# A change to a kernel

A Trainium2 kernel in raw Bass. Each change is traced through the code before it is run; then its result is given, and at the end why.

## The inputs

From the reference program:

~~~python
D_MODEL = 2048
BATCH = 1
SEQ = 512
DEPTH = 1
CHUNK = 64
MIX_WIDTH = D_MODEL
SSM_WIDTH = MIX_WIDTH // 2
POOL_WIDTH = MIX_WIDTH - SSM_WIDTH
SSM_GROUP = 16
SSM_GROUPS = SSM_WIDTH // SSM_GROUP
SSM_STATE = 64
POOL_WINDOWS = (2, 4, 8, 16)
POOL_GROUPS = len(POOL_WINDOWS)
POOL_GROUP = POOL_WIDTH // POOL_GROUPS
D_FF = ((8 * D_MODEL // 3 + 255) // 256) * 256
EPS = 1e-6
DT_MIN = 1e-3
DT_MAX = 1e-1
kernel_name = "hybrid_s5_multiscale_pool_block"
_drawn_inputs = setup_inputs
def setup_inputs(seed: int = 0) -> dict:
    key = jax.random.key(seed)
    ks = jax.random.split(key, 24)
    f32 = jnp.float32
    nrm = lambda k, shape, s: jax.random.normal(k, shape, f32) * s
    gain = lambda k, shape: 1.0 + 0.02 * jax.random.normal(k, shape, f32)
    G, P, H = SSM_GROUPS, SSM_STATE, SSM_GROUP
    lam_im0 = jnp.pi * jnp.arange(P, dtype=f32)
    return {
        "x": jax.random.normal(ks[0], (BATCH, SEQ, D_MODEL), f32),
        "norm_mix": gain(ks[1], (DEPTH, D_MODEL)),
        "w_in": nrm(ks[2], (DEPTH, D_MODEL, MIX_WIDTH), D_MODEL ** -0.5),
        "lambda_re": -0.5 + 0.01 * jax.random.normal(ks[3], (DEPTH, G, P), f32),
        "lambda_im": lam_im0 + 0.01 * jax.random.normal(ks[4], (DEPTH, G, P), f32),
        "log_step": jax.random.uniform(ks[5], (DEPTH, G), f32, math.log(DT_MIN), math.log(DT_MAX)),
        "b_re": nrm(ks[6], (DEPTH, G, P, H), (2.0 * H) ** -0.5),
        "b_im": nrm(ks[7], (DEPTH, G, P, H), (2.0 * H) ** -0.5),
        "c_re": nrm(ks[8], (DEPTH, G, H, P), (2.0 * P) ** -0.5),
        "c_im": nrm(ks[9], (DEPTH, G, H, P), (2.0 * P) ** -0.5),
        "d_skip": nrm(ks[10], (DEPTH, G, H), 1.0),
        "w_glu": nrm(ks[11], (DEPTH, SSM_WIDTH, SSM_WIDTH), SSM_WIDTH ** -0.5),
        "b_glu": nrm(ks[12], (DEPTH, SSM_WIDTH), 0.01),
        "w_pool": nrm(ks[13], (DEPTH, POOL_GROUPS, POOL_GROUP, POOL_GROUP), POOL_GROUP ** -0.5),
        "b_pool": nrm(ks[14], (DEPTH, POOL_GROUPS, POOL_GROUP), 0.01),
        "pool_scale": gain(ks[15], (DEPTH, POOL_WIDTH)),
        "w_out": nrm(ks[16], (DEPTH, MIX_WIDTH, D_MODEL), MIX_WIDTH ** -0.5),
        "norm_ffn": gain(ks[17], (DEPTH, D_MODEL)),
        "w_gate": nrm(ks[18], (DEPTH, D_MODEL, D_FF), D_MODEL ** -0.5),
        "w_up": nrm(ks[19], (DEPTH, D_MODEL, D_FF), D_MODEL ** -0.5),
        "w_down": nrm(ks[20], (DEPTH, D_FF, D_MODEL), D_FF ** -0.5),
        "norm_final": gain(ks[21], (D_MODEL,)),
    }
def setup_inputs(seed=0):
    import zlib
    import numpy as np
    out = dict(_drawn_inputs(seed))
    spreads = {}
    factors = {'norm_mix': 4.434,
     'lambda_re': 64.0,
     'lambda_im': 31.0,
     'log_step': 31.904,
     'b_re': 43.608,
     'b_im': 44.04,
     'c_re': 43.84,
     'c_im': 43.552,
     'b_glu': 186.409,
     'b_pool': 8.0,
     'pool_scale': 5.025,
     'norm_ffn': 12.511,
     'norm_final': 21.157}
    for name, (base, spread) in spreads.items():
        noise = np.random.default_rng([zlib.crc32(name.encode()), seed]).standard_normal(out[name].shape)
        drawn = base * np.exp(spread * noise) if base else spread * noise
        out[name] = __import__('jax').numpy.asarray(drawn.astype(out[name].dtype))
    for name, factor in factors.items():
        out[name] = (out[name] * factor).astype(out[name].dtype)
    return out
~~~

## The kernel

This version passes the check below. Parts that the changes do not touch are left out, as marked.

~~~python
import math
from contextlib import ExitStack
import concourse.bass as bass
from concourse import mybir
D_MODEL = 2048
SEQ = 512
SSM_WIDTH = 1024
GROUPS, STATE, GCH = 64, 64, 16
WINDOWS = (2, 4, 8, 16)
POOL_GROUP = 256
D_FF = ((8 * D_MODEL // 3 + 255) // 256) * 256
EPS = 1e-6
P = 128
KT = D_MODEL // P
NW = 512
CH = 8
NC = SEQ // CH
ROUNDS = 4
FG = D_FF // NW
RAW_SLOTS = 3
SPLIT_SLOTS = 3
LATE_SLOTS = 8 - SPLIT_SLOTS
def emit(nc, x, norm_mix, w_in, lambda_re, lambda_im, log_step, b_re, b_im, c_re, c_im, d_skip,
         w_glu, b_glu, w_pool, b_pool, pool_scale, w_out, norm_ffn, w_gate, w_up, w_down,
         norm_final, out):
    f32, f32r, i32 = mybir.dt.float32, mybir.dt.float32r, mybir.dt.int32
    ALU, ACT, AX = mybir.AluOpType, mybir.ActivationFunctionType, mybir.AxisListType
    mult, add, sub = ALU.mult, ALU.add, ALU.subtract
    base = (nc.sbuf_base + 63) // 64 * 64
    end = nc.sbuf_usable_end
    def at(name, shape, dt, offset):
        size = 4
        for n in shape[1:]:
            size *= n
        assert offset + size <= end, (name, offset, size, end)
        return nc.alloc_sbuf_tensor_at(name, shape, dt, offset=offset)
    KB = 1024
    R_H = base
    R_A = R_H + 64 * KB
    R_W = R_A + 32 * KB
    R_S = R_W + RAW_SLOTS * 4 * KB + SPLIT_SLOTS * 8 * KB
    H_hi = at("H_hi", [P, KT, SEQ], f32r, R_H)
    H_lo = at("H_lo", [P, KT, SEQ], f32r, R_H + 32 * KB)
    x_tok = at("x_tok", [P, 4, D_MODEL], f32, R_A)
    UG = at("UG", [P, 8, CH, NC], f32, R_A)
    V = at("V", [P, 8, CH, NC], f32, R_A + 16 * KB)
    res_tok = at("res_tok", [P, 4, D_MODEL], f32, R_A)
    raw = [at(f"raw{i}", [P, 2, NW], f32, R_W + 4 * KB * i) for i in range(RAW_SLOTS)]
    R_W2 = R_W + RAW_SLOTS * 4 * KB
    w_hi = [at(f"w_hi{i}", [P, 2, NW], f32r, R_W2 + 8 * KB * i) for i in range(SPLIT_SLOTS)]
    w_lo = [at(f"w_lo{i}", [P, 2, NW], f32r, R_W2 + 8 * KB * i + 4 * KB) for i in range(SPLIT_SLOTS)]
    top = [R_S]
    def take(name, shape, dt=f32, part=P):
        size = 4
        for n in shape:
            size *= n
        t = at(name, [part, *shape], dt, top[0])
        top[0] += (size + 31) // 32 * 32
        return t
    ident = take("ident", [P])
    ones = take("ones", [P])
    vecs = take("vecs", [P])
    rstd = take("rstd", [SEQ])
    ssq = take("ssq", [4, 4])
    rtok = take("rtok", [4])
    vtok = take("vtok", [4])
# ... lines 67 to 81 stand in the diff
    QR = [take(f"q{k}", [8, CH, GCH]) for k in ("re", "im")]
    zr = take("zr", [8, NC])
# ... lines 84 to 91 stand in the diff
    s_re = take("s_re", [8, NC + 1])
    s_im = take("s_im", [8, NC + 1])
    yt = at("yt", [64, CH, 2, P], f32, R_QT)
    tmp1024 = at("tmp1024", [P, 8, CH, GCH], f32, R_Q + 8 * KB)
    c_raw = [at(f"c_raw{k}", [P, 8, STATE], f32, R_Q + 2 * KB * k) for k in range(2)]
    b_raw = [at(f"b_raw{k}", [P, 4, 8, GCH], f32, R_QT + 2 * KB * k) for k in range(2)]
    t512 = [at(f"t512_{k}", [P, 32, GCH], f32, R_Q + 4 * KB + 2 * KB * k) for k in range(2)]
    pw = [at(f"pw{k}", [P, 4, 32], f32, R_Q + 4 * KB + 512 * k) for k in range(2)]
    pt = [at(f"pt{k}", [P, 32, 32], f32, R_A + 16 * KB + 4 * KB * k) for k in range(2)]
# ... lines 101 to 106 stand in the diff
    M_lo = at("M_lo", [P, 8, SEQ], f32r, R_T + 16 * KB)
    gsig = at("gsig", [P, 4, SEQ], f32, R_T + 32 * KB)
    pmix = at("pmix", [P, 4, SEQ], f32, R_T + 40 * KB)
    pl = [take(f"pl{k}", [CH, NC]) for k in range(2)]
    pl_s = take("pl_s", [2, CH])
    dpl = [at(f"dpl{k}", [P, CH, NC], f32, R_Q + 8 * KB + 2 * KB * k) for k in range(2)]
    dpl_s = at("dpl_s", [P, 2, CH], f32, R_Q + 12 * KB)
    F_hi = at("F_hi", [P, 4, SEQ], f32r, R_T)
    F_lo = at("F_lo", [P, 4, SEQ], f32r, R_T + 8 * KB)
    gate = at("gate", [P, 4, SEQ], f32, R_T + 16 * KB)
    fsq = at("fsq", [P, NW], f32, R_H)
# ... lines 118 to 125 stand in the diff
        def sem(name):
            return ctx.enter_context(nc.semaphore(name))
        free = [sem("half0_free"), sem("half1_free")]
        x_loaded = [sem(f"x_loaded{i}") for i in range(4)]
        raw_full = [sem(f"raw_full{i}") for i in range(RAW_SLOTS)]
        hi_done = sem("w_hi_done")
# ... lines 132 to 143 left out
        consts = sem("consts_ready")
        x_hi = sem("x_hi")
        x_lo = sem("x_lo")
        x_sq = sem("x_squares")
        trig_in = sem("trig_in")
        trig = sem("trig")
        chain = sem("dve_chain")
        gp_chain = sem("gp_chain")
        var_rdy = sem("mean_square_ready")
# ... lines 153 to 160 stand in the diff
        pooled = sem("pooled")
        pool_rdy = sem("pooled_split")
        g_rdy = sem("g_split")
        ms_rdy = sem("mixed_ssm_split")
        mp_rdy = sem("mixed_pool_split")
        silu_done = sem("silu_done")
# ... lines 167 to 174 left out
        jobs = {}
        uses = [0, 0]
        def job(name, half):
            jobs[name] = (half, uses[half], uses[half] + 1)
# ... lines 179 to 182 left out
        assert PER % RAW_SLOTS == 0 and PER % SPLIT_SLOTS == 0
        IN_COLS = (0, 1, 3, 2)
        after = {0: [("xt", 1)], 1: [("vec", 0)], 2: [("xt", 2)], 3: [("xt", 3)], 4: [("ct", 0)],
                 5: [("rms", 0)]}
        for r in range(ROUNDS):
# ... lines 188 to 191 left out
        for s, p in enumerate((P_OUT + 8, P_OUT + 16, P_OUT + 28, P_GATE)):
# ... lines 193 to 206 left out
        for number, (name, s, pairs) in enumerate(products):
# ... lines 208 to 214 left out
        aux_count = {name: n + 1 for n, name in enumerate(aux_order)}
        loop_uses = tuple(uses)
        G = jobs["gate"][0]
        LOOP = {"gate": (G, 0), "down0": (1 - G, 0), "down1": (G, 1), "down2": (1 - G, 1),
                "down3": (G, 2), "up": (1 - G, 2)}
        assert jobs["up"][0] == 1 - G
        LAST_HALF = (G, 1 - G, G, 1 - G)
        def split_slot(n):
            m = n - P_LAST
            if 0 <= m < LATE_SLOTS:
                return late[m]
            slot = (m - LATE_SLOTS if m >= 0 else n) % SPLIT_SLOTS
            return w_hi[slot], w_lo[slot]
        def slot_used(n):
            m = n - P_LAST
            if n < SPLIT_SLOTS or 0 <= m < LATE_SLOTS:
                return None
            return n - SPLIT_SLOTS + 1 - (LATE_SLOTS if m >= 0 else 0)
# ... lines 233 to 235 left out
        def wait_half(eng, name):
            half, need, _ = jobs[name]
            if need:
                eng.wait_ge(free[half], need)
            return half
        def wait_emptied(eng, name):
            half, _, then = jobs[name]
            eng.wait_ge(free[half], then)
        def wait_aux(eng, name):
            eng.wait_ge(aux_done, aux_count[name])
        def loop_free(name, i, after):
            half, nth = LOOP[name]
            return free[half], i * 3 + (loop_uses[half] + nth + after)
        def pair_src(w, rows, cols):
            return w[0, rows:rows + 2 * P, cols].rearrange("(k p) n -> p k n", p=P)
        def static_src(n):
            def cols(s):
                return slice(s * NW, (s + 1) * NW)
# ... lines 254 to 260 left out
                return w_pool[0, 2 * m:2 * m + 2, :, :].rearrange("g (k p) d -> p g k d", p=P)
            if n < P_GATE:
                s, _, m = out_pair(n)
                return pair_src(w_out, 256 * m, cols(s))
            if n < P_UP:
                return pair_src(w_gate, 256 * (n - P_GATE), cols(0))
# ... lines 267 to 272 stand in the diff
            s, a, o = 2 ** level, level_sums(sums, k, level), level_sums(sums, k, level + 1)
            if s < CH:
                step(engine.tensor_tensor(o[:, s:, :], a[:, s:, :], a[:, :CH - s, :], add))
                step(engine.tensor_tensor(o[:, 0:s, 1:], a[:, 0:s, 1:], a[:, CH - s:, :NC - 1], add))
                step(engine.tensor_copy(o[:, 0:s, 0:1], a[:, 0:s, 0:1]))
            else:
                step(engine.tensor_tensor(o[:, :, 1:], a[:, :, 1:], a[:, :, :NC - 1], add))
                step(engine.tensor_copy(o[:, :, 0:1], a[:, :, 0:1]))
            settle()
        def window_mean(engine, step, settle, sums, head, k):
            w, v, cur = WINDOWS[k // 2], V[:, k, :, :], level_sums(sums, k, levels(k))
            nj, ncol = min(w, CH), max(1, w // CH)
            for c in range(ncol):
                step(engine.tensor_tensor(head[:, c, 0:nj], cur[:, 0:nj, c], inv_n[:, c, 0:nj], mult))
            settle()
            for c in range(ncol):
                step(engine.tensor_tensor(head[:, c, 0:nj], head[:, c, 0:nj], v[:, 0:nj, c], sub))
            if engine is nc.vector:
                settle()
                step(engine.scalar_tensor_tensor(out=v, in0=cur, scalar=1.0 / w, in1=v,
                                                 op0=mult, op1=sub))
            else:
                step(engine.tensor_scalar(cur, cur, 1.0 / w, None, mult))
                settle()
                step(engine.tensor_tensor(v, cur, v, sub))
            settle()
            for c in range(ncol):
                ins = engine.tensor_copy(v[:, 0:nj, c], head[:, c, 0:nj])
                if c < ncol - 1:
                    step(ins)
# ... lines 303 to 305 left out
        def _(sp):
            def load(n, src, done=None):
                if n >= RAW_SLOTS:
                    sp.wait_ge(lo_done, n - RAW_SLOTS + 1 if done is None else done)
# ... lines 310 to 312 left out
                sp.dma_start(dst, src).then_inc(raw_full[n % RAW_SLOTS], 16)
            def load_x(s):
                for j in range(2):
                    sp.dma_start(x_tok[64 * j:64 * j + 64, :, NW * s:NW * s + NW],
                                 x[0].rearrange("(c t j) n -> j c t n", t=4, j=2)
                                 [j, :, :, NW * s:NW * s + NW]).then_inc(x_loaded[s], 16)
            def rows(v):
                return v.rearrange("o (r p) -> (o r) p", p=P)
            def load_vectors():
                for q in range(2):
                    sp.dma_start(lstep[64 * q:64 * q + 64, :, :],
                                  log_step[0].rearrange("(b q g) -> q b g", q=2, g=8)[q]
                                  .partition_broadcast(64)).then_inc(step_loaded, 16)
                for k, lam in enumerate((lambda_re, lambda_im)):
                    for b in range(4):
                        r0 = 64 + 32 * k + 8 * b
                        sp.dma_start(vec_rows[r0:r0 + 8, :].rearrange("g (q p) -> g q p", q=2),
                                      lam[0, 16 * b:16 * b + 16, :]
                                      .rearrange("(q g) p -> g q p", q=2)).then_inc(rows_loaded, 16)
                for src, r0, n in ((rows(norm_mix), 0, 16), (rows(norm_ffn), 16, 16),
                                   (rows(b_glu), 32, 8),
                                   (b_pool.rearrange("o k (r p) -> (o k r) p", p=P), 40, 8),
                                   (rows(pool_scale), 48, 8),
                                   (d_skip.rearrange("o (r g) h -> (o r) (g h)", g=8), 56, 8)):
                    sp.dma_start(vec_rows[r0:r0 + n, :], src).then_inc(rows_loaded, 16)
            def load_c():
                for k, cm in enumerate((c_re, c_im)):
                    sp.dma_start(c_raw[k][:, :, :],
                                  cm[0].rearrange("(b g) h p -> (g h) b p", g=8)).then_inc(c_loaded, 16)
            def load_b(q):
                for k, bm in enumerate((b_re, b_im)):
                    for b in range(4):
                        sp.dma_start(b_raw[k][64 * q:64 * q + 64, b, :, :],
# ... lines 346 to 352 left out
            def store_u(r):
                wait_emptied(sp, f"in{r // 2}")
                sp.dma_start(u_dram[2 * r:2 * r + 2].rearrange("b p k c -> p b k c"),
                             UG[:, 2 * r:2 * r + 2, :, :]).then_inc(u_stored, 16)
            def load_u8(r):
                sp.wait_ge(u_stored, 32 * (r // 2 + 1))
                if r:
                    wait_aux(sp, f"e{r - 1}")
                for d in range(CH):
# ... lines 362 to 369 stand in the diff
                    load_c()
                if n in (4, 5):
                    load_b(n - 4)
                for r in store_at.get(n, ()):
# ... lines 374 to 379 stand in the diff
                        sp.wait_ge(pool_rdy, 8)
                    load_x(n - (P_OUT + 6))
            with nc.sync.Fori(0, FG - 1) as i:
                for m in range(PER):
                    if m < 8:
                        src = w_gate[0, 256 * m:256 * m + 256, bass.ds(i * NW + NW, NW)]
                    elif m < 16:
# ... lines 387 to 392 left out
            for m in range(8):
                c, kp = divmod(m, 2)
                load(P_LAST + m, pair_src(w_down, (FG - 1) * NW + 256 * kp, slice(c * NW, (c + 1) * NW)))
            sp.dma_start(gfin[:, :], norm_final.partition_broadcast(P)).then_inc(gf_loaded, 16)
            for t in range(4):
                for part in range(2):
                    cs = slice(2 * NW * part, 2 * NW * (part + 1))
                    sp.wait_ge(o_rdy, 2 * t + part + 1)
                    for j in range(2):
                        sp.dma_start(out[0, 2 * t + j:SEQ:CH, cs], res_tok[64 * j:64 * j + 64, t, cs]) \
                            .then_inc(out_stored, 16)
            sp.wait_ge(out_stored, 16 * 16)
        @block.scalar
        def _(act):
            def round_hi(n, full=None, used=None):
# ... lines 408 to 411 left out
                nc.scalar.copy(split_slot(n)[0][:, :, :], raw[n % RAW_SLOTS][:, :, :]).then_inc(hi_done, 1)
            def h_tiles(kind, s):
                wait_aux(act, f"{kind}{s}")
                half = jobs[f"{kind}{s}"][0]
                for b in range(4):
                    k, tile = h_tile(kind, s, b)
                    nc.scalar.activation(H_hi[:, tile, :], ps[:, half, b, :], ACT.Copy,
                                         scale=vecs[:, k:k + 1]).then_inc(x_hi, 1)
            def square(t, rows_=x_tok, before=0):
                if before + t:
                    act.wait_ge(x_sq, before + t)
                nc.scalar.activation(sq_junk[:, :], rows_[:, t, :], ACT.Square,
                                     accum_out=ssq[:, t, 0:1]).then_inc(x_sq, 1)
# ... lines 425 to 442 left out
            nc.scalar.activation(par[:, 8, :], par[:, 6, :], ACT.Sin).then_inc(trig, 1)
            nc.scalar.activation(par[:, 9, :], par[:, 7, :], ACT.Sin).then_inc(trig, 1)
# ... lines 445 to 448 left out
            def small(kind, r):
                half = jobs[key(kind, r)][0]
                if kind == "a":
                    wait_aux(act, f"a{r}")
                    for b in range(4):
                        last = nc.scalar.copy(
# ... lines 455 to 460 stand in the diff
                    if r:
                        act.wait_ge(s_rdy, r)
                    for k, st in enumerate((s_re, s_im)):
                        last = nc.scalar.copy(st[:, :, 1:],
                                              ps[:, half, k, :].rearrange("p (g c) -> p g c", g=8))
                    last.then_inc(free[half], 1)
                elif kind == "i":
                    wait_aux(act, f"i{r}")
                    for b in range(4):
                        last = nc.scalar.copy(
                            yt[:, :, b // 2, 64 * (b % 2):64 * (b % 2) + 64]
                            .rearrange("c j (g h) -> c g j h", h=GCH),
                            ps[0:64, half, b, :].rearrange("c (g j h) -> c g j h", g=4, h=GCH))
                    last.then_inc(free[half], 1)
                elif kind == "y":
                    wait_aux(act, f"y{r}")
                    for q in range(2):
                        last = nc.scalar.activation(
                            UG[:, 2 * r + q, :, :], ps[:, half, q, :].rearrange("p (j c) -> p j c", j=CH),
                            ACT.Gelu)
                    last.then_inc(free[half], 1)
                elif kind == "rt":
                    h_tiles("rt", r)
            for n in range(6, P_LOOP):
# ... lines 485 to 488 left out
                for s in range(2):
                    if behind == P_GLU + 4 * s + 3:
                        act.wait_ge(w_used, behind + 1)
                        half = jobs[f"gl{s}"][0]
                        if s:
                            act.wait_ge(ms_rdy, 4)
                        for b in range(4):
                            last = nc.scalar.activation(gsig[:, b, :], ps[:, half, b, :], ACT.Sigmoid,
                                                        bias=vecs[:, 32 + 4 * s + b:33 + 4 * s + b])
                        last.then_inc(free[half], 1)
# ... lines 499 to 525 left out
                        act.wait_ge(fin_sq, m)
                    nc.scalar.activation(fsq[:, :], res_tok[:, t, NW * c:NW * c + NW], ACT.Square,
                                         accum_out=ssq[:, t, c:c + 1]).then_inc(fin_sq, 1)
                act.wait_ge(var_rdy, 3 + t)
                nc.scalar.activation(stok[:, t:t + 1], vtok[:, t:t + 1], ACT.Sqrt).then_inc(root_done, 1)
        @block.gpsimd
# ... lines 532 to 552 stand in the diff
                nc.gpsimd.tensor_tensor(lo[:, :, :], raw[n % RAW_SLOTS][:, :, :],
                                        hi[:, :, :].bitcast(f32), sub).then_inc(lo_done, 1)
            steps = [0]
            def step(ins):
                steps[0] += 1
                ins.then_inc(gp_chain, 1)
            def settle():
                gp.wait_ge(gp_chain, steps[0])
            pieces = [(k, level) for k in range(4, 8) for level in range(levels(k) + 1)]
# ... lines 562 to 567 stand in the diff
                    wait_emptied(gp, "in2")
                for k, level in pieces[:2]:
                    pieces.pop(0)
                    if level < levels(k):
                        shifted_add(nc.gpsimd, step, settle, pl, k, level)
                    else:
                        window_mean(nc.gpsimd, step, settle, pl, pl_s, k).then_inc(pooled, 1)
                        gp.wait_ge(pooled, k - 3)
# ... lines 576 to 582 left out
        def _(dve):
            steps = [0]
            def step(ins):
                steps[0] += 1
                ins.then_inc(chain, 1)
            def settle():
                dve.wait_ge(chain, steps[0])
            def tt(o, a, b, op):
                step(nc.vector.tensor_tensor(o, a, b, op))
            def ts(o, a, s1, s2, op0, op1=None):
                if op1 is None:
                    step(nc.vector.tensor_scalar(o, a, s1, None, op0))
                else:
                    step(nc.vector.tensor_scalar(o, a, s1, s2, op0, op1))
            def stt(o, a, s, b, op0, op1):
                step(nc.vector.scalar_tensor_tensor(out=o, in0=a, scalar=s, in1=b, op0=op0, op1=op1))
            def inverse_root(y, var, root, nth):
                dve.wait_ge(root_done, nth)
                step(nc.vector.reciprocal(y, root))
# ... lines 602 to 611 left out
            half = jobs["gains"][0]
            nc.vector.tensor_copy(vecs[:, 0:KT], ps[:, half, 0, 0:KT]).then_inc(free[half], 1)
            wait_emptied(dve, "gains")
            def h_tiles(kind, s):
                wait_aux(dve, f"{kind}{s}")
                half = jobs[f"{kind}{s}"][0]
                for b in range(4):
                    k, tile = h_tile(kind, s, b)
                    dve.wait_ge(x_hi, k + 1)
                    last = nc.vector.scalar_tensor_tensor(
                        out=H_lo[:, tile, :], in0=ps[:, half, b, :], scalar=vecs[:, k:k + 1],
# ... lines 623 to 625 left out
                last.then_inc(free[half], 1)
# ... lines 627 to 631 left out
            def mean_square(nth):
                dve.wait_ge(x_sq, 4 * nth)
                nc.vector.tensor_scalar(vtok[:, :], ssq[:, :, 0], 1.0 / D_MODEL, EPS, mult, add) \
                    .then_inc(var_rdy, 1)
            def take_rstd(name):
                wait_aux(dve, name)
                half = jobs[name][0]
                nc.vector.tensor_copy(rstd[:, :], ps[:, half, 0, :]).then_inc(free[half], 1)
                wait_emptied(dve, name)
            h_tiles("xt", 0)
            h_tiles("xt", 1)
            wait_aux(dve, "vec")
            half = jobs["vec"][0]
# ... lines 645 to 651 stand in the diff
            def exp_parts(src, two_n, f, em1):
                ts(f, src, -88.0, 88.0, ALU.max, ALU.min)
                settle()
                ts(two_n, f, LOG2E, MAGIC, mult, add)
                settle()
                ts(two_n, two_n, MAGIC, None, sub)
# ... lines 658 to 666 left out
                ts(pari[:, :], two_n, 127.0, 2.0 ** 23, add, mult)
                settle()
                step(nc.vector.tensor_copy(two_n, pari[:, :].bitcast(f32)))
# ... lines 670 to 690 left out
            settle()
            ts(v_[7], v_[6], -1.0, None, mult)
            settle()
            tt(v_[7], v_[7], v_[6], ALU.min)
            settle()
            nc.vector.tensor_scalar(v_[7], v_[7], math.pi / 2, None, add).then_inc(trig_in, 1)
# ... lines 697 to 703 stand in the diff
            half = jobs["ct"][0]
            step(nc.vector.tensor_copy(ct_re[:, :, :, :].rearrange("p b g h -> p (b g h)"),
                                       ps[:, half, 0, :]))
            nc.vector.tensor_scalar(ct_in[:, :, :, :].rearrange("p b g h -> p (b g h)"),
                                    ps[:, half, 1, :], -1.0, None, mult).then_inc(free[half], 1)
            wait_emptied(dve, "ct")
# ... lines 710 to 721 left out
            step(nc.vector.memset(lp_re[:, 0, :], 1.0))
            step(nc.vector.memset(lp_im[:, 0, :], 0.0))
# ... lines 724 to 732 left out
            step(nc.vector.reciprocal(v_[21], v_[16]))
# ... lines 734 to 753 left out
            def cols(v, n):
                return v.unsqueeze(2).to_broadcast([P, 32, n])
# ... lines 756 to 758 left out
            cmul((by_state(bb_re), by_state(bb_im)), (cols(v_[17], GCH), cols(v_[19], GCH)),
                 (by_state(b_raw[0]), by_state(b_raw[1])), t512[0][:, :, :], t512[1][:, :, :])
            for first, n, by in ((2, 1, 1), (3, 2, 2), (5, 4, 4)):
                fac = [t[:, by, :].unsqueeze(1).to_broadcast([P, n, 32]) for t in (lp_re, lp_im)]
# ... lines 763 to 766 left out
            shape4 = [P, 8, CH, GCH]
            tmp = tmp1024[:, :, :, :]
            Q_re, Q_im = QR[0][:, :, :, :], QR[1][:, :, :, :]
            def power(t, first, r):
                return t[:, first:first + CH, 8 * r:8 * r + 8].rearrange("p d g -> p g d") \
                    .unsqueeze(3).to_broadcast(shape4)
            def chan(t, r):
                return t[:, r, :, :].unsqueeze(2).to_broadcast(shape4)
            def build_q(r):
# ... lines 776 to 778 left out
                tt(tmp, power(lp_im, 0, r), chan(bb_im, r), mult)
                settle()
                tt(Q_re, Q_re, tmp, sub)
                tt(Q_im, power(lp_re, 0, r), chan(bb_im, r), mult)
                settle()
                tt(tmp, power(lp_im, 0, r), chan(bb_re, r), mult)
# ... lines 785 to 795 stand in the diff
                tt(tmp, power(lp_im, 1, r), chan(ct_in, r), mult)
                settle()
                tt(Q_re, Q_re, tmp, add)
                tt(Q_im, power(lp_re, 1, r), chan(ct_in, r), mult)
                settle()
                tt(tmp, power(lp_im, 1, r), chan(ct_re, r), mult)
# ... lines 802 to 819 stand in the diff
                                                   scalar=vecs[:, k:k + 1], in1=BD[:, q, 0, :],
                                                   op0=mult, op1=add).then_inc(bd_rdy, 1)
            def states(r):
                wait_emptied(dve, f"e{r}")
                pc, pn = ph_c[:, 8 * r:8 * r + 8, :], ph_s[:, 8 * r:8 * r + 8, :]
# ... lines 825 to 836 left out
                for z in (zr, zi):
                    for g in range(8):
                        rho = v_[10][:, 8 * r + g:8 * r + g + 1].to_broadcast([P, NC])
                        step(nc.vector.tensor_tensor_scan(z[:, g, :], rho, z[:, g, :], 0.0, mult, add))
# ... lines 841 to 848 left out
                settle()
                nc.vector.tensor_tensor(S_im, S_im, ZT, add).then_inc(s_rdy, 1)
                dve.wait_ge(s_rdy, r + 1)
            def small(kind, r):
                if kind == "a" and r == ROUNDS - 1:
# ... lines 854 to 863 stand in the diff
                step(nc.vector.tensor_copy(hi, src))
                settle()
                nc.vector.tensor_tensor(lo, src, hi.bitcast(f32), sub).then_inc(done, 1)
            def projection(s):
                dve.wait_ge(w_used, 8 * s + 8)
                half, first = jobs[f"in{s}"][0], 4 * IN_COLS[s]
                for b in range(4):
                    dst = (UG, V)[first // 8][:, first % 8 + b, :, :]
                    ins = nc.vector.tensor_tensor(
                        dst, ps[:, half, b, :].rearrange("p (j c) -> p j c", j=CH),
                        rstd[:, :].rearrange("p (j c) -> p j c", j=CH), mult)
                ins.then_inc(free[half], 1)
# ... lines 876 to 896 left out
            step(nc.vector.memset(ph_c[:, :, 0:1], 1.0))
            step(nc.vector.memset(ph_s[:, :, 0:1], 0.0))
# ... lines 899 to 908 left out
            for pair in range(9, P_GLU):
                if pair % 8 == 7:
                    if pair == P_GLU - 1:
                        for k in range(4, 6):
                            split_g(k)
                    projection(pair // 8)
# ... lines 915 to 921 stand in the diff
                step(window_mean(nc.vector, step, settle, dpl, dpl_s, k))
                settle()
                split_pooled(k)
            for k in range(6, 8):
                split_g(k)
# ... lines 927 to 935 left out
            def pool_mixed(s):
                dve.wait_ge(w_used, P_POOL + s + 1)
                half = jobs[f"po{s}"][0]
                for b in range(4):
                    k = 4 * s + b
                    ins = nc.vector.tensor_scalar(pmix[:, b, :], ps[:, half, b, :], vecs[:, 40 + k:41 + k],
                                                  vecs[:, 48 + k:49 + k], add, mult)
                ins.then_inc(free[half], 1)
# ... lines 944 to 960 left out
            for s in range(4):
                dve.wait_ge(w_used, P_OUT + 8 * s + 8)
                dve.wait_ge(x_loaded[s], 64)
                half = jobs[f"wo{s}"][0]
                for t in range(4):
                    cell = (slice(None), t, slice(NW * s, NW * s + NW))
                    ins = nc.vector.tensor_tensor(res_tok[cell], ps[:, half, t, :], x_tok[cell], add)
                ins.then_inc(free[half], 1)
# ... lines 969 to 972 left out
            def gate_out(half, used):
                dve.wait_ge(w_used, used)
                for b in range(4):
                    ins = nc.vector.tensor_tensor(gate[:, b, :], ps[:, half, b, :], rstd[:, :], mult)
                ins.then_inc(free[half], 1)
# ... lines 978 to 982 left out
            def up_out(half, used, scaled, freed, ff, new):
                dve.wait_ge(w_used, used)
                dve.wait_ge(scaled_rdy, scaled)
                for b0 in (0, 2):
                    for b in (b0, b0 + 1):
                        ins = nc.vector.tensor_tensor(gate[:, b, :], ps[:, half, b, :], gate[:, b, :],
# ... lines 989 to 992 left out
                    else:
                        ins.then_inc(free[half], 1)
# ... lines 995 to 1001 left out
            gate_out(jobs["gate"][0], P_UP)
            gate_scale(1)
            half, _, then = jobs["up"]
            up_out(half, P_LOOP, 4, (free[half], then), 1, 1)
            with nc.vector.Fori(0, FG - 1) as i:
                dve.wait_ge(ff_rdy, i * 4 + 4)
                gate_out(LOOP["gate"][0], i * PER + (P_LOOP + 8))
                for c in range(4):
                    half = LOOP[f"down{c}"][0]
                    dve.wait_ge(w_used, i * PER + (P_LOOP + 8 + 2 * c + 2))
                    for t in range(4):
                        cell = res_tok[:, t, NW * c:NW * c + NW]
                        ins = nc.vector.tensor_tensor(cell, ps[:, half, t, :], cell, add)
                    ins.then_inc(free[half], 1)
# ... lines 1016 to 1020 left out
            for t in range(4):
                for c in range(4):
                    dve.wait_ge(down_done, 4 * t + c + 1)
                    cell = res_tok[:, t, NW * c:NW * c + NW]
                    nc.vector.tensor_tensor(cell, ps[:, LAST_HALF[t], c, :], cell, add).then_inc(fin_rdy, 1)
                dve.wait_ge(fin_sq, 4 * t + 4)
                ts_ = slice(t, t + 1)
                step(nc.vector.tensor_reduce(rtok[:, ts_], ssq[:, t, :], AX.X, add))
# ... lines 1029 to 1032 left out
                for part in range(2):
                    cs = slice(2 * NW * part, 2 * NW * (part + 1))
# ... lines 1035 to 1038 left out
        def _(pe):
            mm = nc.tensor.matmul
            def three(o, a, b, first, last):
                (ah, al), (bh, bl) = a, b
                for part, (a_, b_) in enumerate(((ah, bh), (ah, bl), (al, bh))):
                    ins = mm(o, a_, b_, start=first and part == 0, stop=last and part == 2)
                return ins
            def weight_pair(n, half, acts, first, last):
                wh, wl = split_slot(n)
                for kt in range(2):
                    for b in range(4):
                        cs = slice(P * b, P * b + P)
                        ins = three(ps[:, half, b, :], (wh[:, kt, cs], wl[:, kt, cs]), acts[kt],
                                    first and kt == 0, last and kt == 1)
                return ins
            def h_at(k):
# ... lines 1055 to 1061 stand in the diff
                .then_inc(aux_done, 1)
            def small(kind, r):
                half = wait_half(pe, key(kind, r))
                if kind in ("xt", "rt"):
                    if kind == "xt":
                        pe.wait_ge(x_loaded[r], 32)
# ... lines 1068 to 1070 left out
                    for b in range(4):
                        for t in range(4):
                            k = 4 * r + b
                            ins = nc.tensor.transpose(ps[:, half, b, P * t:P * t + P],
                                                      rows_[:, t, P * k:P * k + P], ident[:, :])
                elif kind == "vec":
                    pe.wait_ge(rows_loaded, 16 * 14)
                    ins = nc.tensor.transpose(ps[:, half, 0, 0:P], vec_rows[:, :], ident[:, :])
                elif kind == "ct":
                    pe.wait_ge(c_loaded, 32)
                    for k in range(2):
                        for b in range(4):
                            ins = nc.tensor.transpose(
                                ps[:, half, k, P * b:P * b + P],
                                c_raw[k][:, 2 * b:2 * b + 2, :].rearrange("p b s -> p (b s)"), ident[:, :])
                elif kind in ("rms", "rms2"):
                    pe.wait_ge(diag_rdy, 4 if kind == "rms" else 8)
                    ins = mm(ps[:, half, 0, :], ones[:, :], diag[:, :, :].rearrange("p t n -> p (t n)"),
                             start=True, stop=True)
                elif kind == "a":
                    pe.wait_ge(q_rdy, r + 1)
                    for k in range(2):
                        for g in range(8):
                            ins = nc.tensor.transpose(
# ... lines 1095 to 1110 stand in the diff
                    for k in range(2):
                        for q in range(2):
                            rows = slice(64 * q, 64 * q + 64)
                            for g in range(8):
                                ins = mm(ps[rows, half, k, NC * g:NC * g + NC], QT[:, k, g, rows],
                                         U8[:, q, g, :], start=True, stop=True)
# ... lines 1117 to 1125 stand in the diff
                                         QR[k][rows, g, :, :].rearrange("p j h -> p (j h)"),
                                         start=k == 0, stop=k == 1)
                elif kind == "y":
                    wait_emptied(pe, f"i{r}")
                    pe.wait_ge(bd_rdy, 2 * (r + 1))
                    for q in range(2):
                        o = ps[:, half, q, :]
                        for d in range(CH):
                            mm(o[:, NC * d:], BD[:, q, d, :],
                               UG[:, 2 * r + q, 0:CH - d, :].rearrange("p j c -> p (j c)"),
                               start=d == 0, stop=False)
                        for j in range(CH):
                            ins = mm(o[:, NC * j:NC * j + NC], yt[:, j, q, :], ident[0:64, 0:NC],
                                     start=False, stop=j == CH - 1)
                ins.then_inc(aux_done, 1)
            small("xt", 0)
            for n in range(P_GLU):
                s, m = divmod(n, 8)
                half = jobs[f"in{s}"][0]
# ... lines 1145 to 1148 left out
                elif s == 0:
# ... lines 1150 to 1154 left out
            for n in range(P_GLU, P_POOL):
                s, m = divmod(n - P_GLU, 4)
                half = jobs[f"gl{s}"][0]
# ... lines 1158 to 1165 left out
            for s in range(2):
# ... lines 1167 to 1171 left out
                for b in range(4):
                    g, mt = divmod(b, 2)
                    for kt in range(2):
                        cs = slice(256 * kt + P * mt, 256 * kt + P * mt + P)
                        ins = three(ps[:, half, b, :], (wh[:, g, cs], wl[:, g, cs]),
                                    h_at(8 + 4 * s + 2 * g + kt), kt == 0, kt == 1)
                ins.then_inc(w_used, 1)
            def token_pair(n, half, acts, first, last):
                wh, wl = split_slot(n)
                for kt in range(2):
                    ah, al = acts[kt]
                    for t in range(4):
                        ts_ = slice(P * t, P * t + P)
                        ins = three(ps[:, half, t, :], (ah[:, ts_], al[:, ts_]),
                                    (wh[:, kt, :], wl[:, kt, :]), first and kt == 0, last and kt == 1)
                return ins
            for n in range(P_OUT, P_GATE):
                s, place, m = out_pair(n)
                half = jobs[f"wo{s}"][0]
# ... lines 1191 to 1232 left out
            for t in range(4):
                half, ts_ = LAST_HALF[t], slice(P * t, P * t + P)
                if t < 2:
                    pe.wait_ge(free[half], loop_uses[half] + 3 * (FG - 1))
                for c in range(4):
                    if t >= 2:
                        pe.wait_ge(fin_rdy, 4 * (t - 2) + c + 1)
                    for k in range(4):
# ... lines 1241 to 1247 left out
                        ins = three(ps[:, half, c, :], (F_hi[:, k, ts_], F_lo[:, k, ts_]),
# ... lines 1249 to 1253 left out
def kernel(**inputs):
# ... lines 1255 to 1260 left out
    for name in _INS:
        a = np.ascontiguousarray(inputs[name])
        arrays[f"in_{name}"] = a
        args.append(nc.dram_tensor(f"in_{name}", a.shape, mb.dt.from_np(a.dtype), kind="ExternalInput").ap())
    args.append(nc.dram_tensor("out_0", (1, SEQ, D_MODEL), mb.dt.float32, kind="ExternalOutput").ap())
# ... lines 1266 to 1268 left out
~~~

## The check

Each version is built for the chip and then run in the instruction-level simulator with its race detector on. The run must end, and the outputs must be finite and agree with the reference within bounds. A version can fail by a data race, a semaphore race, a deadlock, NaN or inf, wrong values, a read of memory that it has not written, or a refusal by the build. The simulator fills memory that was never written with NaN and refuses most reads of bytes that still belong to an earlier tile.

## Change 1, to the kernel above

~~~diff
--- before.py
+++ after.py
@@ -67,15 +67,13 @@
     stok = take("stok", [4])
     inv_n = take("inv_n", [2, CH])
     R_T = top[0]
-    mask = take("mask", [8, GCH])
     bb_re = take("bb_re", [4, 8, GCH])
     bb_im = take("bb_im", [4, 8, GCH])
     ct_re = take("ct_re", [4, 8, GCH])
     ct_in = take("ct_in", [4, 8, GCH])
     lp_re = take("lp_re", [CH + 1, 32])
     lp_im = take("lp_im", [CH + 1, 32])
-    par = take("par", [24, 32])
-    pari = take("pari", [32], i32)
+    par = take("par", [22, 32])
     ph_c = take("ph_c", [32, NC])
     ph_s = take("ph_s", [32, NC])
     R_Q = top[0]
@@ -84,8 +82,7 @@
     zi = take("zi", [8, NC])
     zt = take("zt", [8, NC])
     BD = take("BD", [2, CH, P])
-    Q2 = [at(f"q2{k}", [P, CH, 8, GCH], f32, top[0] - 8 * KB + 4 * KB * n)
-          for n, k in enumerate(("re", "im"))]
+    taps = take("taps", [2, 8, GCH])
     R_QT = top[0]
     QT = take("QT", [2, 8, P])
     U8 = take("U8", [2, 8, NC])
@@ -101,6 +98,7 @@
     vec_rows = at("vec_rows", [P, P], f32, R_QT + 4 * KB)
     gain_rows = at("gain_rows", [KT, P], f32, R_QT + 6 * KB)
     lstep = at("lstep", [P, 4, 8], f32, R_QT + 5 * KB)
+    pari = at("pari", [P, 32], i32, R_QT + 5 * KB + 128)
     sq_junk = at("sq_junk", [P, D_MODEL], f32, R_Q + 14 * KB)
     diag = at("diag", [P, 4, P], f32, R_Q + 8 * KB)
     M_hi = at("M_hi", [P, 8, SEQ], f32r, R_T)
@@ -118,8 +116,9 @@
     gfin = at("gfin", [P, D_MODEL], f32, R_T + 24 * KB)
     late = [[at(f"late_{part}{m}", [P, 2, NW], f32r, R_T + (32 + 8 * m + 4 * k) * KB)
              for k, part in enumerate(("hi", "lo"))] for m in range(LATE_SLOTS)]
-    assert R_T + (32 + 8 * LATE_SLOTS) * KB <= top[0]
+    assert R_T + (32 + 8 * LATE_SLOTS) * KB <= end
     u_dram = nc.dram_tensor("u_dram", (8, P, CH, NC), f32).ap()
+    taps_dram = nc.dram_tensor("taps_dram", (ROUNDS, CH, GCH, 2, 8, GCH), f32).ap()
     ctx = ExitStack()
     with ctx:
         ps = ctx.enter_context(nc.psum_tensor("ps", [P, 2, 4, 512], f32))
@@ -153,8 +152,10 @@
         root_done = sem("root_done")
         diag_rdy = sem("diag_ready")
         q_rdy = sem("q_ready")
-        q2_rdy = sem("q2_ready")
         r_rdy = sem("r_ready")
+        bd_clear = sem("bd_clear")
+        taps_stored = sem("taps_stored")
+        bd_loaded = sem("bd_loaded")
         bd_rdy = sem("bd_ready")
         s_cleared = sem("s_cleared")
         s_rdy = sem("s_ready")
@@ -267,6 +268,7 @@
             return pair_src(w_up, 256 * (n - P_UP), cols(0))
         def levels(k):
             return WINDOWS[k // 2].bit_length() - 1
+        IDENT, ALL_CONSTS = 3, 3 + 2 * CH
         def level_sums(sums, k, level):
             return V[:, k, :, :] if level == 0 else sums[level % 2][:, :, :]
         def shifted_add(engine, step, settle, sums, k, level):
@@ -362,8 +364,23 @@
                     sp.dma_start(U8[16 * d:16 * d + 16, :, :, :],
                                  u_dram[2 * r:2 * r + 2, :, CH - 1 - d, :]
                                  .rearrange("q (g h) c -> h q g c", h=GCH)).then_inc(u8_loaded, 16)
+            def move_taps(r):
+                wait_emptied(sp, f"b{r}")
+                sp.dma_start(taps_dram[r].rearrange("d k q g h -> (d k) (q g h)"),
+                             taps[:, :, :, :].rearrange("p q g h -> p (q g h)")).then_inc(taps_stored, 16)
+                if r == 0:
+                    sp.wait_ge(bd_clear, 1)
+                else:
+                    wait_aux(sp, f"y{r - 1}")
+                sp.wait_ge(taps_stored, 16 * (r + 1))
+                for g in range(8):
+                    blk = slice(GCH * g, GCH * g + GCH)
+                    sp.dma_start(BD[blk, :, :, blk],
+                                 taps_dram[r][:, :, :, g, :].rearrange("d k q h -> k q d h")) \
+                        .then_inc(bd_loaded, 16)
             store_at = {13: (0, 1), 21: (2, 3)}
             u8_at = {13: 0, 17: 1, 23: 2, 29: 3}
+            taps_at = {15: 0, 21: 1, 27: 2, 33: 3}
             for n in range(RAW_SLOTS, P_LOOP):
                 load(n, static_src(n))
                 if n == 3:
@@ -374,6 +391,8 @@
                     store_u(r)
                 if n in u8_at:
                     load_u8(u8_at[n])
+                if n in taps_at:
+                    move_taps(taps_at[n])
                 if P_OUT + 6 <= n < P_OUT + 10:
                     if n == P_OUT + 6:
                         sp.wait_ge(ms_rdy, 8)
@@ -455,6 +474,12 @@
                             QT[:, b // 2, 4 * (b % 2):4 * (b % 2) + 4, :],
                             ps[:, half, b, :].rearrange("p (g q) -> p g q", g=4))
                     last.then_inc(free[half], 1)
+                elif kind == "b":
+                    wait_aux(act, f"b{r}")
+                    if r:
+                        act.wait_ge(taps_stored, 16 * r)
+                    nc.scalar.copy(taps[:, :, :, :].rearrange("p q g h -> p (q g h)"),
+                                   ps[:, half, 0, 0:2 * P]).then_inc(free[half], 1)
                 elif kind == "e":
                     wait_aux(act, f"e{r}")
                     act.wait_ge(s_cleared, 2)
@@ -532,21 +557,12 @@
         def _(gp):
             nc.gpsimd.memset(ident[:, :], 0.0).then_inc(consts, 1)
             nc.gpsimd.memset(ones[:, :], 1.0).then_inc(consts, 1)
-            nc.gpsimd.memset(mask[:, :, :], 1.0).then_inc(consts, 1)
-            gp.wait_ge(consts, 3)
+            gp.wait_ge(consts, 2)
             nc.gpsimd.affine_select(out=ident[:, :], in_=ident[:, :], compare_op=ALU.not_equal, fill=1.0,
                                     base=0, pattern=[[-1, P]], channel_multiplier=1).then_inc(consts, 1)
-            nc.gpsimd.affine_select(out=mask[:, :, :], in_=mask[:, :, :], compare_op=ALU.is_ge, fill=0.0,
-                                    base=0, pattern=[[-GCH, 8], [0, GCH]], channel_multiplier=1) \
-                .then_inc(consts, 1)
-            gp.wait_ge(consts, 5)
-            nc.gpsimd.affine_select(out=mask[:, :, :], in_=mask[:, :, :], compare_op=ALU.is_ge, fill=0.0,
-                                    base=GCH - 1, pattern=[[GCH, 8], [0, GCH]], channel_multiplier=-1) \
-                .then_inc(consts, 1)
             for c in range(2):
                 for j in range(CH):
                     nc.gpsimd.memset(inv_n[:, c, j:j + 1], 1.0 / (CH * c + j + 1)).then_inc(consts, 1)
-            ALL_CONSTS = 6 + 2 * CH
             def rest_lo(n, done=None):
                 gp.wait_ge(hi_done, n + 1 if done is None else done)
                 hi, lo = split_slot(n)
@@ -562,6 +578,9 @@
             gp.wait_ge(consts, ALL_CONSTS)
             for n in range(P_LOOP):
                 rest_lo(n)
+                if n == 8:
+                    gp.wait_ge(x_sq, 4)
+                    nc.gpsimd.memset(BD[:, :, :, :], 0.0).then_inc(bd_clear, 1)
                 if n < 26:
                     continue
                 if n == 26:
@@ -645,7 +664,7 @@
             nc.vector.tensor_copy(vecs[:, KT:P], ps[:, half, 0, KT:P]).then_inc(free[half], 1)
             wait_emptied(dve, "vec")
             lr, li = vecs[:, 64:96], vecs[:, 96:128]
-            v_ = [par[:, k, :] for k in range(24)]
+            v_ = [par[:, k, :] for k in range(22)]
             LOG2E, MAGIC = 1.0 / math.log(2.0), 1.5 * 2.0 ** 23
             LN2_HI = 0.693145751953125
             LN2_LO = math.log(2.0) - LN2_HI
@@ -697,7 +716,7 @@
             mean_square(1)
             h_tiles("xt", 2)
             exp_parts(v_[4], v_[0], v_[1], v_[2])
-            dve.wait_ge(consts, 6)
+            dve.wait_ge(consts, IDENT)
             spread_rms(1)
             h_tiles("xt", 3)
             wait_aux(dve, "ct")
@@ -785,11 +804,6 @@
                 settle()
                 nc.vector.tensor_tensor(Q_im, Q_im, tmp, add).then_inc(q_rdy, 1)
                 dve.wait_ge(q_rdy, r + 1)
-                if r:
-                    wait_aux(dve, f"y{r - 1}")
-                for k in range(2):
-                    nc.vector.tensor_copy(Q2[k][:, :, :, :].rearrange("p d g h -> p g d h"),
-                                          QR[k][:, :, :, :]).then_inc(q2_rdy, 1)
             def build_r(r):
                 wait_aux(dve, f"b{r}")
                 tt(Q_re, power(lp_re, 1, r), chan(ct_re, r), mult)
@@ -802,18 +816,8 @@
                 settle()
                 nc.vector.tensor_tensor(Q_im, Q_im, tmp, sub).then_inc(r_rdy, 1)
                 dve.wait_ge(r_rdy, r + 1)
-            def taps(r):
-                wait_aux(dve, f"b{r}")
-                half = jobs[f"b{r}"][0]
-                mk = mask[:, :, :].rearrange("p g h -> p (g h)").unsqueeze(1).to_broadcast([P, 4, P])
-                for b in range(4):
-                    ins = nc.vector.tensor_tensor(
-                        BD[:, b // 2, 4 * (b % 2):4 * (b % 2) + 4, :],
-                        ps[:, half, b, :].rearrange("p (d m) -> p d m", d=4), mk, mult)
-                    if b < 3:
-                        step(ins)
-                ins.then_inc(free[half], 1)
-                settle()
+            def skip(r):
+                dve.wait_ge(bd_loaded, 16 * 8 * (r + 1))
                 for q in range(2):
                     k = 56 + 2 * r + q
                     nc.vector.scalar_tensor_tensor(out=BD[:, q, 0, :], in0=ident[:, :],
@@ -854,10 +858,10 @@
                     for k in range(4):
                         split_g(k)
                 elif kind == "b":
-                    taps(r)
+                    build_r(r)
                 elif kind == "e":
-                    build_r(r)
                     states(r)
+                    skip(r)
                 elif kind == "i" and r + 1 < ROUNDS:
                     build_q(r + 1)
             def split_tile(src, hi, lo, done):
@@ -915,7 +919,7 @@
                 for kind, r in after.get(pair, []):
                     small(kind, r)
             wait_emptied(dve, "in3")
-            dve.wait_ge(consts, 6 + 2 * CH)
+            dve.wait_ge(consts, ALL_CONSTS)
             for k in range(4):
                 for level in range(levels(k)):
                     shifted_add(nc.vector, step, settle, dpl, k, level)
@@ -1055,7 +1059,7 @@
                 return H_hi[:, k, :], H_lo[:, k, :]
             def m_at(k):
                 return M_hi[:, k, :], M_lo[:, k, :]
-            pe.wait_ge(consts, 6)
+            pe.wait_ge(consts, IDENT)
             pe.wait_ge(gains_loaded, 16)
             half = wait_half(pe, "gains")
             nc.tensor.transpose(ps[:, half, 0, 0:KT], gain_rows[:, :], ident[0:KT, 0:KT]) \
@@ -1095,16 +1099,14 @@
                                 ps[:, half, 2 * k + g // 4, P * (g % 4):P * (g % 4) + P],
                                 QR[k][:, g, :, :].rearrange("p d h -> p (d h)"), ident[:, :])
                 elif kind == "b":
-                    pe.wait_ge(q2_rdy, 2 * (r + 1))
-                    for q in range(2):
-                        rows = slice(64 * q, 64 * q + 64)
-                        for d in range(CH):
-                            o = ps[:, half, 2 * q + d // 4, P * (d % 4):P * (d % 4) + P]
-                            mm(o, Q2[0][rows, d, :, :].rearrange("p g h -> p (g h)"), ct_re[rows, r, :, :].rearrange("p g h -> p (g h)"),
-                               start=True, stop=False)
-                            ins = mm(o, Q2[1][rows, d, :, :].rearrange("p g h -> p (g h)"),
-                                     ct_in[rows, r, :, :].rearrange("p g h -> p (g h)"),
-                                     start=False, stop=True)
+                    for g in range(8):
+                        for q in range(2):
+                            rows = slice(64 * q, 64 * q + 64)
+                            col = P * q + GCH * g
+                            for k, c_ in enumerate((ct_re, ct_in)):
+                                ins = mm(ps[:, half, 0, col:col + GCH],
+                                         QR[k][rows, g, :, :].rearrange("p d h -> p (d h)"),
+                                         c_[rows, r, g, :], start=k == 0, stop=k == 1)
                 elif kind == "e":
                     wait_emptied(pe, f"a{r}")
                     pe.wait_ge(u8_loaded, 16 * CH * (r + 1))
@@ -1117,9 +1119,9 @@
                 elif kind == "i":
                     pe.wait_ge(s_rdy, r + 1)
                     pe.wait_ge(r_rdy, r + 1)
-                    for q in range(2):
-                        rows = slice(64 * q, 64 * q + 64)
-                        for g in range(8):
+                    for g in range(8):
+                        for q in range(2):
+                            rows = slice(64 * q, 64 * q + 64)
                             o = ps[0:64, half, 2 * q + g // 4, P * (g % 4):P * (g % 4) + P]
                             for k, st in enumerate((s_re, s_im)):
                                 ins = mm(o, st[rows, g, 0:NC],
~~~

### Trace

1. Hunks in order.
- `mask` removed; `par` goes from 24 to 22 rows; `pari` leaves the take list.
- `Q2` alias removed; new `taps` [128, 2, 8, 16] taken after `BD`.
- `pari` placed at `R_QT + 5 KB + 128`.
- The `late` assert now compares with `end`.
- New `taps_dram` (4, 8, 16, 2, 8, 16).
- Semaphore `q2_rdy` removed; `bd_clear`, `taps_stored`, `bd_loaded` added.
- `IDENT, ALL_CONSTS = 3, 19`.
- SP: `move_taps(r)` stores `taps` to DRAM, then loads eight diagonal blocks of `BD`; called at n = 15, 21, 27, 33.
- ACT: kind "b" copies `ps[:, half, 0, 0:256]` to `taps` and increments `free[half]`.
- GpSimd: mask setup removed; `BD` memset at n = 8 behind `x_sq`, incrementing `bd_clear`.
- DVE: `v_` has 22 entries; `consts` waits renamed; `Q2` copies removed; `taps(r)` becomes `skip(r)`; `build_r` moves to "b", `skip` follows `states` in "e".
- PE: `consts` wait; "b" matmuls rewritten into bank 0; the loops of "i" swapped.

2. `consts` count. GpSimd increments: two memsets (2), one `affine_select` (3), sixteen `inv_n` memsets (19). `ALL_CONSTS = 3 + 16 = 19` agrees. Is `wait_ge(consts, 3)` met by the right instruction? The `affine_select` follows `gp.wait_ge(consts, 2)`, and sixteen memsets follow it unwaited. The Trainium skill, "GPSIMD Engine Reference", says each Q7 core works through instructions in turn and an instruction completes when all eight have finished. Every core finishes the select before its share of the next memset, so 3 is the select's increment.

3. Space. Before `R_Q`: mask 512 B, two `par` rows 256 B and `pari` 128 B go, 896 B in all; `taps` adds 1024 B; net growth 128 B. Offsets from `R_Q`: `QR` 0–8 KB, `zr`/`zi`/`zt` 8–14 KB, `BD` 14–22 KB, `taps` 22–23 KB, `R_QT` = 23 KB. `sq_junk` covers 14–22 KB, exactly `BD`, and misses `taps`. The `base` and `end` values are not printed, so the total cannot be formed. The highest printed index is `v_[21]`, inside 22 rows.

4. `pari`. `lstep` is 4·8·4 = 128 B at `R_QT + 5 KB`; `pari` occupies the next 128 B, below `gain_rows` at 6 KB and above `vec_rows` (4 KB to 4.5 KB). It is written by `ts(pari...)` before its read. It aliases `QT`, whose first write is the ACT copy of "a0", behind `wait_aux` and `pe.wait_ge(q_rdy, 1)`; `q_rdy` comes from `build_q`, after the settled parameter work. Ordered.

5. `BD` clear. Does the memset meet the squares in `sq_junk`? `gp.wait_ge(x_sq, 4)` waits for the four first squares. SP waits `bd_clear` ≥ 1 before the first block load. Off-diagonal blocks stay zero: `skip` adds `ident * d_skip`, which touches only values on the diagonal. The second group of squares follows the `wo` jobs, after all rounds.

6. `move_taps` protocol. r = 0: SP waits for ACT's `free` increment, stores, waits `taps_stored` ≥ 16, issues eight loads, `bd_loaded` → 128. DVE waits 128, and `bd_rdy` → 2 releases "y0". r = 1: ACT waits `taps_stored` ≥ 16 before overwriting `taps`; SP waits `wait_aux("y0")` before reloading `BD`, which implies `skip(0)` and all round-0 loads have finished; thresholds 32 and 256. r = 3: 64 and 512. Only one store is in flight, and `bd_loaded` is awaited only at full totals, so no count is ambiguous. Shapes: destination [16 k, 2 q, 8 d, 16 h], source `k q d h` the same; runs are 64 B; both sides fp32, so no cast on SP.

7. Removed waits. `wait_aux(dve, y{r-1})` guarded `Q2`/`BD` writes; SP now holds it. `pe.wait_ge(q2_rdy)` is gone, but "b" reads `QR`, which "a" awaited through `q_rdy`. `build_r` keeps `wait_aux(dve, b{r})` before overwriting `QR`. The order of jobs in `after` is in lines left out, so a cycle through SP at n = 15…33 cannot be traced.

8. PE "b", accumulation bits. Order: g = 0: q = 0 (col 0, k = 0 start, k = 1), q = 1 (col 128, k = 0, k = 1); g = 1: cols 16, 144; last g = 7: cols 112, 240. Each group closes before the next `start` clears the bank's bits, and clearing leaves data. The values would be right: output [128 (d h), 16], contraction over 64 states.

9. PE "b", banks. Operands `QR[k][rows...]` and `c_[rows, r, g, :]` start at partition 0 for q = 0 and 64 for q = 1, with K = 64. The Trainium skill, "TensorE: Matmul & The Clock Gate", says the row tile follows the operands' start partition and that matmuls in distinct row groups run concurrently. So q = 0 and q = 1 are different row tiles. Both write `ps[:, half, 0, ...]`: bank 0, all 128 partitions, all four quadrants, 16 fp32 columns each. The last matmul of (g = 0, q = 0) and the first of (g = 0, q = 1) are neighbours with no semaphore between them; only the final `ins.then_inc(aux_done, 1)` exists. The Trainium skill, "PSUM — Partial Sum Buffer", states that different row tiles may not access one bank together, that software must synchronise them, and that two such writes into one bank × quadrant raise the collision error at four or more fp32 columns. The old code sent q to banks `2 * q + d // 4`, never shared. The new code alternates row tiles in one bank fifteen times a round. This is a bank conflict.

10. PE "i". The bank stays `2 * q + g // 4`: q = 0 uses banks 0–1, q = 1 banks 2–3. Interleaving alternates row tiles over different banks, and each group is still closed before the next begins. Safe.

11. `late` slots reach `R_T` + 72 KB. From `R_T`: 8 KB + 2304 B + 2816 B + 16 KB = 29 KB to `R_Q`; then 23 + 8 + 4 KB, `s_re`/`s_im` 4160 B, `pl` 4 KB, `pl_s` 64 B: 73,856 B against 73,728 B. Inside.

12. Weighing. Counts, aliases and the DMA chain close. No build refusal follows from the printed lines, though space at `end` is unknown. The certain structural fault is step 9, met in round 0 at job "b0", independent of schedule since the two matmuls are adjacent on PE. Forecast: failure by PSUM bank conflict; a pass remains possible if the detector treats same-engine matmuls as ordered.

Verdict before the run: it fails with a data race (chance of passing: 24 in 100).

### Result

The version failed with a data race.

~~~text
PsumBankConflict: PSUM bank conflict (core 0): PE WRITE(ps) and the earlier PE WRITE(ps) both use PSUM bank 4, partitions 0-31, and nothing orders them: the earlier instruction is PE instruction #357 and engine PE is only synchronized with PE instructions through #331. PSUM collision: two Tensor Engine matmuls from different row tiles (stationary operands at SBUF partitions 0 and 64, tiling mode 64x128) write the same PSUM bank quadrant (partitions 0-127 and 0-127) without ordering. The PE array runs different row tiles of one tiling mode concurrently; on trn2 this is NRT error 1004 (PSUM_COLLISION) at 4 or more fp32 columns per matmul and silently wrong sums at 1-2 columns.
Prior Instruction I-3277 :  PE Matmult out=[dt.float32@ps_set+2048:[[4096, 128], [1, 16]]] in=[dt.float32@ct_in_76_set:[[512, 64], [1, 16]], dt.float32@qim_83_set:[[1024, 64], [1, 128]]] start_tensor_calc=False stop_tensor_calc=True tile_size=(64, 128) tile_position=(0, 0) 
Current Instruction I-3278 :  PE Matmult out=[dt.float32@ps_set+2176:[[4096, 128], [1, 16]]] in=[dt.float32@ct_re_75_set+32768:[[512, 64], [1, 16]], dt.float32@qre_82_set+65536:[[1024, 64], [1, 128]]] start_tensor_calc=True stop_tensor_calc=False tile_size=(64, 128) tile_position=(64, 0) 
~~~

## Trying a fix

Step 9 found this. I-3277 is (g = 0, q = 0), `ct_in`, at `ps+2048`; I-3278 is (g = 0, q = 1), `ct_re`, at `ps+2176`: columns 0 and 128 of bank 4, `half` 1. Giving each q its own bank needs no wait; ACT must then read both.

~~~diff
--- before.py
+++ after.py
@@ -479,6 +479,6 @@
                     if r:
                         act.wait_ge(taps_stored, 16 * r)
-                    nc.scalar.copy(taps[:, :, :, :].rearrange("p q g h -> p (q g h)"),
-                                   ps[:, half, 0, 0:2 * P]).then_inc(free[half], 1)
+                    nc.scalar.copy(taps[:, :, :, :].rearrange("p q g h -> p q (g h)"),
+                                   ps[:, half, 0:2, 0:P]).then_inc(free[half], 1)
                 elif kind == "e":
                     wait_aux(act, f"e{r}")
@@ -1103,7 +1103,7 @@
                         for q in range(2):
                             rows = slice(64 * q, 64 * q + 64)
-                            col = P * q + GCH * g
+                            col = GCH * g
                             for k, c_ in enumerate((ct_re, ct_in)):
-                                ins = mm(ps[:, half, 0, col:col + GCH],
+                                ins = mm(ps[:, half, q, col:col + GCH],
                                          QR[k][rows, g, :, :].rearrange("p d h -> p (d h)"),
                                          c_[rows, r, g, :], start=k == 0, stop=k == 1)
~~~

Row tile 0 now writes only bank 0 of the half and row tile 64 only bank 1, as job "i" already separates them. Eight groups of 16 columns fill 128 columns per bank, and ACT reads 2 by 128 values in the order of `taps`. No semaphore count or space changes. The remaining risk is a later fault in the DMA chain or a cycle through left-out job positions, since the failed run stopped at the first "b" job. Chance of passing: 77 in 100.

The patched version passed the check.

The run confirms that a bank per row tile, with ACT reading both banks, removes the conflict and that the check finds nothing behind it; the patched version was not run on a chip. The patch cures the fault without adding a wait. It gives up only the packing of both `q` values into one bank, and keeps `taps`, `move_taps` and the 16-column matmuls. Job "i" needs no mending, since its row tiles already use separate banks.

## Why change 1 failed

The deciding rule is in the Trainium skill, "PSUM — Partial Sum Buffer": different row tiles must not write one bank at once, whatever the columns. Before the change the bank index `2 * q + d // 4` kept each row tile in banks of its own. A chip would be harmed too (not run): 16 fp32 columns per matmul is past the four at which that page reports error 1004.

The trace in hindsight. Step 9 decided it; its "bank 0" is counted within `half`. The byte sums of steps 3 and 11 (896, 128, 73,856, 73,728) and the fifteen switches recount correctly.

Step 5's placing of the second squares after all rounds rested on left-out lines; steps 3 and 7 left the space at `end` and a cycle through SP open. The failing version built, and the patched version, which keeps `move_taps` and the swapped "i" loops, passed, which closes these for the check. The message answers step 12's doubt: matmuls from different row tiles of one tiling mode that write the same PSUM bank quadrant are not treated as ordered. The trace named no second fault, and the run of the patched version showed none.

To carry over. When a change repacks the PSUM outputs of matmuls of one tiling mode whose operands start at different partitions (here 0 and 64), check that each row tile keeps its own bank or quadrant, or that a wait or an explicit drain separates them. Disjoint columns and program order on TensorE do not suffice.
